# A change to a kernel

A Trainium2 kernel in raw Bass. Each change is traced through the code before it is run; then its result is given, and at the end why.

## The inputs

From the reference program:

~~~python
D_MODEL = 2048
BATCH = 1
SEQ = 256
DEPTH = 2
N_A_LAYERS = DEPTH // 2
N_B_LAYERS = DEPTH - N_A_LAYERS
EPS = 1e-6
GLA_HEADS = 4
GLA_DK = D_MODEL // 2
GLA_DV = D_MODEL
GLA_HK = GLA_DK // GLA_HEADS
GLA_HV = GLA_DV // GLA_HEADS
GLA_GATE_RANK = 16
GLA_GATE_TAU = 16.0
GLA_CHUNK = 64
GLA_IN = 2 * GLA_DK + 2 * GLA_DV + GLA_GATE_RANK
DIFF_HEAD_DIM = 128
DIFF_HEADS = D_MODEL // (2 * DIFF_HEAD_DIM)
DIFF_VDIM = 2 * DIFF_HEAD_DIM
DIFF_QK = DIFF_HEADS * 2 * DIFF_HEAD_DIM
DIFF_V = DIFF_HEADS * DIFF_VDIM
Q_BLOCK = 128
D_FF = -(-8 * D_MODEL // (3 * 256)) * 256
kernel_name = "yoco_gla_diffattn_hybrid"
_drawn_inputs = setup_inputs
def setup_inputs(seed: int = 0) -> dict:
    key = jax.random.key(seed)
    ks = jax.random.split(key, 24)
    f32 = jnp.float32
    def w(k, shape, fan_in):
        return jax.random.normal(k, shape, f32) * (fan_in ** -0.5)
    def gain(k, shape):
        return 1.0 + 0.02 * jax.random.normal(k, shape, f32)
    return {
        "x": jax.random.normal(ks[0], (BATCH, SEQ, D_MODEL), f32),
        "gla_attn_norm": gain(ks[1], (N_A_LAYERS, D_MODEL)),
        "gla_w_in": w(ks[2], (N_A_LAYERS, D_MODEL, GLA_IN), D_MODEL),
        "gla_w_alpha2": w(ks[3], (N_A_LAYERS, GLA_GATE_RANK, GLA_DK), GLA_GATE_RANK),
        "gla_b_alpha": 0.1 * jax.random.normal(ks[4], (N_A_LAYERS, GLA_DK), f32),
        "gla_head_norm": gain(ks[5], (N_A_LAYERS, GLA_HV)),
        "gla_w_out": w(ks[6], (N_A_LAYERS, GLA_DV, D_MODEL), GLA_DV),
        "kv_norm": gain(ks[7], (D_MODEL,)),
        "w_kv": w(ks[8], (D_MODEL, DIFF_QK + DIFF_V), D_MODEL),
        "k_norm": gain(ks[9], (DIFF_HEAD_DIM,)),
        "diff_attn_norm": gain(ks[10], (N_B_LAYERS, D_MODEL)),
        "diff_w_q": w(ks[11], (N_B_LAYERS, D_MODEL, DIFF_QK), D_MODEL),
        "diff_q_norm": gain(ks[12], (N_B_LAYERS, DIFF_HEAD_DIM)),
        "diff_lambda_q1": 0.1 * jax.random.normal(ks[13], (N_B_LAYERS, DIFF_HEAD_DIM), f32),
        "diff_lambda_k1": 0.1 * jax.random.normal(ks[14], (N_B_LAYERS, DIFF_HEAD_DIM), f32),
        "diff_lambda_q2": 0.1 * jax.random.normal(ks[15], (N_B_LAYERS, DIFF_HEAD_DIM), f32),
        "diff_lambda_k2": 0.1 * jax.random.normal(ks[16], (N_B_LAYERS, DIFF_HEAD_DIM), f32),
        "diff_head_norm": gain(ks[17], (N_B_LAYERS, DIFF_VDIM)),
        "diff_w_out": w(ks[18], (N_B_LAYERS, DIFF_V, D_MODEL), DIFF_V),
        "ffn_norm": gain(ks[19], (DEPTH, D_MODEL)),
        "ffn_w_in": w(ks[20], (DEPTH, D_MODEL, 2 * D_FF), D_MODEL),
        "ffn_w_out": w(ks[21], (DEPTH, D_FF, D_MODEL), D_FF),
    }
def setup_inputs(seed=0):
    import zlib
    import numpy as np
    out = dict(_drawn_inputs(seed))
    spreads = {}
    factors = {'gla_head_norm': 3.921,
     'kv_norm': 4.338,
     'k_norm': 5.731,
     'diff_attn_norm': 6.477,
     'diff_q_norm': 6.87,
     'diff_lambda_q1': 64.0,
     'diff_lambda_k1': 30.572,
     'diff_head_norm': 29.309,
     'ffn_norm': 2.838}
    for name, (base, spread) in spreads.items():
        noise = np.random.default_rng([zlib.crc32(name.encode()), seed]).standard_normal(out[name].shape)
        drawn = base * np.exp(spread * noise) if base else spread * noise
        out[name] = __import__('jax').numpy.asarray(drawn.astype(out[name].dtype))
    for name, factor in factors.items():
        out[name] = (out[name] * factor).astype(out[name].dtype)
    return out
~~~

## The kernel

This version passes the check below. Parts that the changes do not touch are left out, as marked.

~~~python
import math
from contextlib import ExitStack
import numpy as np
import concourse.bass as bass
from concourse import mybir
F32 = mybir.dt.float32
F32R = mybir.dt.float32r
U32 = mybir.dt.uint32
ACT = mybir.ActivationFunctionType
ALU = mybir.AluOpType
AX_X = mybir.AxisListType.X
P = 128
D = 2048
S = 256
TB = S // P
CB = 512
KT = D // P
EPS = 1e-6
H_G, DK, DV, RANK, CHUNK = 4, D // 2, D, 16, 64
HK, HV = DK // H_G, DV // H_G
# ... lines 21 to 24 left out
LAMBDA_INIT = 0.8 - 0.6 * math.exp(-0.3 * 1)
F = -(-8 * D // (3 * 256)) * 256
PAIRS = F // CB
# ... lines 28 to 33 left out
UB = KT // UNIT_KT
UBF = FKT // UNIT_KT
G_BLOCKS, O_BLOCKS, FI_BLOCKS, D_BLOCKS = 12, D // CB, 2 * PAIRS, 12
# ... lines 37 to 41 left out
    UNIT0[_name], BLOCK0[_name] = _u, _b
    _u, _b = _u + _blocks * _units, _b + _blocks
UNITS = _u
# ... lines 45 to 51 stand in the diff
    order += [("probs", 3, False)]
    order += [("diff_o", 2, True), ("diff_o", 3, True), ("diff_x", 3, True)]
    pair, split = {}, {}
    for n, (name, j, is_split) in enumerate(order):
# ... lines 56 to 59 left out
PAIR, SPLIT = transpose_jobs()
TURN_UNIT = {("gla_qk", n): UNIT0["gla_in"] + UB * (n + 1) + 1 for n in range(4)}
TURN_UNIT.update({("gla_o", n): UNIT0["gla_in"] + UB * (9 + n) + 3 for n in range(2)})
TURN_UNIT.update({("gla_x", n): UNIT0["gla_out"] + UB * (n + 1) + 1 for n in range(3)})
TURN_UNIT.update({("ffn0_x", n): UNIT0["ffn_out0"] + UBF * (n + 1) + 1 for n in range(3)})
TURN_UNIT.update({("diff_k", n): UNIT0["diff_in"] + UB * (n + 1) + 1 for n in range(4)})
TURN_UNIT.update({("diff_o", n): UNIT0["diff_in"] + UB * (9 + n) + 4 for n in range(2)})
TURN_UNIT.update({("diff_x", n): UNIT0["diff_out"] + UB * (n + 1) + 1 for n in range(3)})
# ... lines 68 to 73 stand in the diff
GAIN["diff_head"] = GAIN["q"] + 1
GAIN_ROWS = GAIN["diff_head"] + 2 * HD // P
# ... lines 76 to 84 stand in the diff
    same = (i // CHUNK) == (c // CHUNK)
    out = np.zeros((P, C_COLS), np.float32)
    out[:, C_IDENT:C_IDENT + P] = i == c
    out[:, C_MASK:C_MASK + P] = same & (i <= c)
    for tb in range(TB):
        e = out[:, C_DECAY + tb * E_COLS:C_DECAY + (tb + 1) * E_COLS]
        e[:, 0:P] = (same & (i <= c)) / TAU
# ... lines 92 to 98 stand in the diff
          ffn_w_out, const_in, out):
    with ExitStack() as ctx:
        def sb(name, shape, dt=F32, stack=ctx):
            return stack.enter_context(nc.sbuf_tensor(name, shape, dt))
        def sem(name):
            return ctx.enter_context(nc.semaphore(name))
# ... lines 105 to 111 left out
        xT = sb("xT", [P, 2, KT, S], F32R)
        raw = sb("raw", [P, SLOTS, UNIT_KT, CB])
        w_hi = sb("w_hi", [P, SLOTS, UNIT_KT, CB], F32R)
        w_lo = sb("w_lo", [P, SLOTS, UNIT_KT, CB], F32R)
# ... lines 116 to 122 stand in the diff
        x_sq = sb("x_sq", [P, TB, 4])
        x_ss = sb("x_ss", [P, TB])
        x_ms = sb("x_ms", [P, TB])
# ... lines 126 to 135 left out
        neg_lam = sb("neg_lam", [P, 1])
        row_max = sb("row_max", [P, 4])
        neg_max = sb("neg_max", [P, 4])
# ... lines 139 to 144 stand in the diff
            a_raw = sb("a_raw", [P, KT, RANK], F32, s1)
            a_w = sb("a_w", [P, KT, 2 * RANK], F32R, s1)
            a_T = sb("a_T", [2 * RANK, S], F32, s1)
            w_gate = sb("w_gate", [2 * RANK, DK], F32, s1)
            lam_rows = sb("lam_rows", [P, 4, HD], F32, s1)
            with ExitStack() as s2:
                g_q = sb("g_q", [P, FT, S], F32, s2)
                g_k = sb("g_k", [P, FT, S], F32, s2)
# ... lines 153 to 155 left out
                q_far = sb("q_far", [P, FT, P], F32, s2)
            place("gap_g", 0, s1)
            g_oT = sb("g_oT", [P, 2, KT, S], F32R, s1)
# ... lines 159 to 164 stand in the diff
            d_at = sb("d_at", [P, H_D, 3, P], F32, s1)
            d_v = sb("d_v", [P, 2, TB, CB], F32, s1)
            probs = sb("probs", [P, 2, 3 * P], F32, s1)
            place("gap_d", 0, s1)
            with ExitStack() as s2:
                xT_q = sb("xT_q", [P, 2, KT, S], F32R, s2)
            d_oT = sb("d_oT", [P, 2, KT, S], F32R, s1)
        acc = [[ctx.enter_context(nc.psum_tensor(f"acc{p}{tb}", [P, CB], F32)) for tb in range(TB)] for p in range(2)]
# ... lines 173 to 179 stand in the diff
        lo_done = sem("lo_done")
        unit_used = sem("unit_used")
        evacuated = [sem(f"evacuated{p}") for p in range(2)]
# ... lines 183 to 187 left out
        tables_in = sem("tables_in")
# ... lines 189 to 221 left out
        g_rstd_ready = sem("g_rstd_ready")
# ... lines 223 to 225 left out
        probs_ready = sem("probs_ready")
        out_done = sem("out_done")
        h_squares = sem("h_squares")
# ... lines 229 to 234 stand in the diff
        turn_lo = sem("turn_lo")
        k_turned = sem("k_turned")
        def block_end(phase, b, units=UB):
# ... lines 238 to 242 left out
        def landing(buffer):
            return buffer.rearrange("q a n -> q (a n)").rearrange("q (s b k t) -> q s b k t", s=P // SQ, b=TB, t=SQ)
        squares_in = leaving(scratch[:, :])
        squares_at = landing(tok[:, :, :])
# ... lines 247 to 257 stand in the diff
            return hT[:, part, bass.ds(4 * n, 4), tb * P:(tb + 1) * P].rearrange("q k (s t) -> q k s t", t=SQ)
        block = ctx.enter_context(nc.Block())
        @block.sync
        def _(sp):
            def load_gain(name, vec, done):
                rows = vec.rearrange("(r p) -> r p", p=P)
                sp.dma_start(gain_rows[GAIN[name]:GAIN[name] + rows.shape[0], :], rows).then_inc(done, 16)
            sp.dma_start(ident, const_in[:, C_IDENT:C_IDENT + P]).then_inc(ident_in, 16)
            load_gain("attn", attn_norm[0], attn_gain_in)
            tokens_in = x_in[0].rearrange("(t p) n -> p t n", p=P)
            def load_tables():
                for name, vec in (("ffn0", ffn_norm[0]), ("kv", kv_norm), ("diff", diff_norm[0]), ("ffn1", ffn_norm[1]),
# ... lines 270 to 276 stand in the diff
                sp.dma_start(raw[:, slot, :, :], src).then_inc(raw_in[slot], 16)
            all_moves = [(g, s) for g in range(P // SQ) for s in range(P // SQ)]
            def move_squares(layer, n, at):
                moves = all_moves[MOVES_BESIDE * (at - MOVE_UNIT):][:MOVES_BESIDE] if at >= MOVE_UNIT else []
                if at == MOVE_UNIT:
                    sp.wait_ge(h_squares, TB * PAIRS * layer + TB * (n + 1))
                for g, s in moves:
                    sp.dma_start(squares_at[g * SQ:(g + 1) * SQ, s], squares_in[s * SQ:(s + 1) * SQ, g]).then_inc(h_moved, 16)
            def move_turned(u):
                for (name, n), at in TURN_UNIT.items():
                    first = MOVES_BESIDE * (u - at - TURN_MOVE)
                    if first == 0:
                        sp.wait_ge(turn_squares, TB * (TURN[name, n] + 1))
# ... lines 290 to 296 stand in the diff
                            sp.dma_start(dst[g * SQ:(g + 1) * SQ, s], src[s * SQ:(s + 1) * SQ, g]).then_inc(turn_moved, 16)
            def load_block(phase, b, w, col, units=UB):
                rows = w.rearrange("(u j p) n -> u p j n", j=UNIT_KT, p=P)
                for k in range(units):
# ... lines 301 to 304 left out
                    load(u % SLOTS, u, rows[k, :, :, col:col + CB], u // SLOTS)
                    if u < 3:
                        g = u + 1
                        sp.dma_start(x[:, :, g * CB:(g + 1) * CB], tokens_in[:, :, g * CB:(g + 1) * CB]).then_inc(x_in_sem[g], 16)
                    if u == SLOTS - 1:
                        load_tables()
            def load_pair(phase, w, i, layer=None):
                rows = w.rearrange("(u j p) (c n) -> u p j c n", j=UNIT_KT, p=P, n=CB)
                for half in range(2):
                    for k in range(UB):
                        at = half * UB + k
                        if layer is not None:
                            move_squares(layer, i - 1, at)
                        else:
                            move_turned(UNIT0[phase] + at)
                        load(at % SLOTS, UNIT0[phase] + 2 * UB * i + at, rows[k, :, :, half * PAIRS + i, :], None)
            def load_ffn(layer):
                load_pair(f"ffn_in{layer}", ffn_w_in[layer], 0)
                with sp.Fori(1, PAIRS) as i:
                    load_pair(f"ffn_in{layer}", ffn_w_in[layer], i, layer)
                for b in range(O_BLOCKS):
                    load_block(f"ffn_out{layer}", b, ffn_w_out[layer], b * CB, UBF)
            cols = [DK, DK + CB, 0, CB] + [2 * DK + DV + j * CB for j in range(4)] + [2 * DK + j * CB for j in range(4)]
# ... lines 328 to 343 left out
            for b in range(O_BLOCKS):
                for tb in range(TB):
                    sp.wait_ge(evacuated[b % 2], evac_count("ffn_out1", b) - 1 + tb)
                    sp.dma_start(tokens[:, tb, b * CB:(b + 1) * CB], x[:, tb, b * CB:(b + 1) * CB]).then_inc(out_done, 16)
            sp.wait_ge(out_done, 16 * O_BLOCKS * TB)
        @block.gpsimd
        def _(pool):
# ... lines 351 to 361 left out
            def factor(dst, mean, sums, n, length, done):
                nonlocal steps
                steps += 1
                nc.gpsimd.tensor_scalar(mean[:, 0:n], sums[:, 0:n], 1.0 / length, EPS, ALU.mult, ALU.add).then_inc(pool_step, 1)
                pool.wait_ge(pool_step, steps)
                nc.gpsimd.tensor_tensor(dst[:, 0:n], mean[:, 0:n], neg_half[:, 0:n], ALU.pow).then_inc(done, 1)
# ... lines 368 to 375 left out
            for n in range(8):
# ... lines 377 to 382 left out
                nc.gpsimd.tensor_tensor(g_rstd[:, :].rearrange("p (t g) -> p t g", t=TB),
                                        g_inv[:, :].rearrange("p (t g) -> p t g", t=TB),
                                        rstd[:, :].unsqueeze(2).broadcast_to([P, TB, 4]), ALU.mult).then_inc(g_rstd_ready, 1)
# ... lines 386 to 391 left out
        def _(pe):
            def unit(src, kt, n_kt, p, slot, u):
                pe.wait_ge(lo_done, u + 1)
                for j in range(UNIT_KT):
                    for tb in range(TB):
# ... lines 397 to 400 left out
                        last = nc.tensor.matmul(acc[p][tb][:, :], lo, w_hi[:, slot, j, :], start=False,
                                                stop=(kt + j == n_kt - 1))
                last.then_inc(unit_used, 1)
            def transposes(pair, half, tiles):
                if not isinstance(pair, int) or pair > 0:
                    pe.wait_ge(t_free[half], pair)
                for n, tile in enumerate(tiles):
                    last = nc.tensor.transpose(tps[half][:, n * P:(n + 1) * P], tile, ident)
                last.then_inc(t_done[half], 1)
            def transpose_block(pair, src, col=0):
                for half in range(2):
                    transposes(pair, half, [src[:, tb, col + (2 * half + k) * P:col + (2 * half + k + 1) * P]
                                            for k in range(2) for tb in range(TB)])
            def taken(name, b):
                for half in range(2):
                    pe.wait_ge(t_free[half], PAIR[name, b] + 1)
# ... lines 417 to 427 left out
            def gate_low():
                pe.wait_ge(a_lo_done, 1)
                pe.wait_ge(gains_ready, 2)
                for kt in range(KT):
                    for part in range(2):
                        last = nc.tensor.matmul(side[0][0:2 * RANK, 0:S], a_w[:, kt, :], xT[:, part, kt, :],
                                                start=(kt == 0 and part == 0), stop=(kt == KT - 1 and part == 1))
                last.then_inc(a_done, 1)
            def gate_full(n):
# ... lines 437 to 442 left out
                nc.tensor.matmul(side[n % 2][:, :], a_T[:, tb * P:(tb + 1) * P], w_gate[:, half * CB:(half + 1) * CB],
                                 start=True, stop=True).then_inc(z_done, 1)
            def decay_sums(ft, tb):
# ... lines 446 to 458 stand in the diff
                out_ = side[0]
                for tb in range(TB):
# ... lines 461 to 469 left out
                for k in range(2):
                    last = nc.tensor.matmul(out_[:, 3 * P:4 * P], k_far[:, 2 * h + k, :], q_far[:, 2 * h + k, :],
                                            start=(k == 0), stop=(k == 1))
                last.then_inc(at_done, 1)
# ... lines 474 to 482 left out
            def gla_o_turn(h):
                pe.wait_ge(o_tok, h + 1)
                transpose_block(PAIR["gla_o", h], tok)
# ... lines 486 to 542 left out
            def ffn_pair(layer, i, jobs):
                phase = f"ffn_in{layer}"
                for half in range(2):
                    for k in range(UB):
# ... lines 547 to 549 left out
                        at = half * UB + k
# ... lines 551 to 568 left out
            def scores(h):
# ... lines 570 to 573 left out
                if h % 2 == 0:
                    for half in range(2):
                        pe.wait_ge(t_free[half], PAIR["diff_q", h // 2] + 1)
                for c in range(2):
                    nc.tensor.matmul(side[0][:, c * P:(c + 1) * P], d_q[:, 2 * h + c, 0:P], d_k[:, 2 * h + c, 0:P],
                                     start=True, stop=True)
                    last = nc.tensor.matmul(side[1][:, c * S:(c + 1) * S], d_q[:, 2 * h + c, P:S], d_k[:, 2 * h + c, :],
                                            start=True, stop=True)
                last.then_inc(s_done, 1)
# ... lines 583 to 586 left out
            def diff_output(n):
# ... lines 588 to 592 left out
                for half in range(2):
                    pe.wait_ge(t_free[half], PAIR["probs", n] + 1)
                for e in range(2):
                    h, cols = 2 * n + e, slice(e * S, (e + 1) * S)
                    nc.tensor.matmul(side[0][:, cols], d_at[:, h, 2, :], d_v[:, n % 2, 0, cols], start=True, stop=True)
                    nc.tensor.matmul(side[1][:, cols], d_at[:, h, 0, :], d_v[:, n % 2, 0, cols], start=True, stop=False)
                    last = nc.tensor.matmul(side[1][:, cols], d_at[:, h, 1, :], d_v[:, n % 2, 1, cols], start=False, stop=True)
                last.then_inc(o_done, 1)
            def diff_o_turn(n):
                pe.wait_ge(o_tok, H_G + n + 1)
                transpose_block(PAIR["diff_o", n], tok)
            for b in range(D_BLOCKS):
                for k in range(UB):
# ... lines 606 to 609 left out
                    if b == 0 and k == 0:
                        turn_taken("ffn0_x", 2)
                    if b == 0 and k == 2:
                        turn_x("ffn_out0", 3, "ffn0_x")
                    if b == 0 and k == 6:
                        taken("ffn0_x", 3)
                    if 6 <= b <= 9 and k == (5 if b < 9 else 3):
                        probs_turn(b - 6)
                    if 5 <= b <= 8 and k == (4 if b < 6 else 3):
                        pe.wait_ge(evacuated[(b - 1) % 2], evac_count("diff_in", b - 1))
# ... lines 620 to 633 stand in the diff
                if b == 0 and k == 1:
                    diff_output(3)
                if b == 0 and k == 4:
# ... lines 637 to 640 left out
        def _(act):
            act.dma_start(x[:, :, 0:CB], x_in[0].rearrange("(t p) n -> p t n", p=P)[:, :, 0:CB]).then_inc(x_in_sem[0], 16)
            def split(slot, u, rounds):
# ... lines 644 to 646 left out
                nc.scalar.activation(w_hi[:, slot, :, :], raw[:, slot, :, :], ACT.Copy).then_inc(hi_done, 1)
# ... lines 648 to 650 left out
            def gained(half, pair, dst, kt, gain):
                act.wait_ge(t_done[half], pair + 1)
                for e in range(2):
                    last = nc.scalar.activation(dst[:, 0, kt + e, :], tps[half][:, e * S:(e + 1) * S], ACT.Copy,
                                                scale=gains[:, gain[e]:gain[e] + 1])
                last.then_inc(t_hi[half], 1)
            def gained_block(name, n, dst, gain_of):
                for half in range(2):
                    kt = 4 * n + 2 * half
                    gained(half, PAIR[name, n], dst, kt, [gain_of(kt), gain_of(kt + 1)])
            def moved(name, n):
                act.wait_ge(turn_moved, 16 * MOVES * (TURN[name, n] + 1))
            def turned_high(name, n, dst, gain_of):
# ... lines 664 to 670 stand in the diff
            last_square = []
            def square_sum(dst, src, done):
                if last_square:
                    act.wait_ge(*last_square[-1])
                nc.scalar.activation(junk[:, 0:src.shape[1]], src, ACT.Square, accum_out=dst).then_inc(done, 1)
                squares[done] += 1
                last_square.append((done, squares[done]))
            def x_squares(phase, b):
# ... lines 679 to 682 left out
                for tb in range(TB):
                    square_sum(x_sq[:, tb, b:b + 1], x[:, tb, b * CB:(b + 1) * CB], x_sq_done)
            def block_out(phase, b, dst, func=ACT.Copy):
                act.wait_ge(unit_used, block_end(phase, b))
                for tb in range(TB):
                    nc.scalar.activation(dst(tb), acc[b % 2][tb][:, :], func, scale=rstd[:, tb:tb + 1]).then_inc(evacuated[b % 2], 1)
            act.wait_ge(gains_t, 1)
            nc.scalar.activation(gains[:, 0:KT], side[0][:, 0:KT], ACT.Copy).then_inc(gains_ready, 1)
            act.wait_ge(gains_ready, 1)
            def gains_out():
                act.wait_ge(gains_t, 2)
                nc.scalar.activation(gains[:, KT:GAIN_ROWS], side[0][:, KT:GAIN_ROWS], ACT.Copy)
                nc.scalar.activation(gains[:, GAIN["q_scaled"]:GAIN["q_scaled"] + 1], side[0][:, GAIN["q"]:GAIN["q"] + 1],
                                     ACT.Copy, scale=HD ** -0.5)
                nc.scalar.activation(gains[:, GAIN["diff_head_scaled"]:GAIN["diff_head_scaled"] + 2],
                                     side[0][:, GAIN["diff_head"]:GAIN["diff_head"] + 2], ACT.Copy,
                                     scale=1.0 - LAMBDA_INIT).then_inc(gains_ready, 1)
# ... lines 700 to 705 left out
            def gate_log1p(tb):
# ... lines 707 to 711 left out
                nc.scalar.activation(scratch[:, :], scratch[:, :], ACT.Exp, scale=-1.0).then_inc(act_step, 1)
                act.wait_ge(act_step, 2 * tb + 2)
                nc.scalar.activation(scratch[:, :], scratch[:, :], ACT.Ln, bias=1.0).then_inc(z_ln, 1)
            def decays(ft):
                for tb in range(TB):
# ... lines 717 to 723 left out
                    nc.scalar.activation(scratch[:, tb * CB + E_COLS:tb * CB + E_COLS + P], side[tb][:, 0:P], ACT.Exp,
                                         scale=-1.0).then_inc(e_exp, 1)
# ... lines 726 to 737 left out
            for b in range(G_BLOCKS):
                for k in range(UB):
# ... lines 740 to 745 left out
                    if b == 0 and k == 5:
                        act.wait_ge(gate_in, 16)
                        nc.scalar.activation(a_w[:, :, 0:RANK], a_raw[:, :, :], ACT.Copy).then_inc(a_hi_done, 1)
                    if k == 0 and 1 <= b <= 4:
                        if b == 1:
                            act.wait_ge(rstd_ready, 1)
                        else:
                            act.wait_ge(turn_squares, TB * (TURN["gla_qk", b - 2] + 1))
# ... lines 754 to 758 left out
                    if b == 1 and k == 2:
                        act.wait_ge(a_done, 1)
                        nc.scalar.activation(a_T[:, :], side[0][0:2 * RANK, 0:S], ACT.Copy).then_inc(a_T_ready, 1)
# ... lines 762 to 795 left out
            def h_high(layer, n):
                act.wait_ge(h_moved, 16 * MOVES * PAIRS * layer + 16 * MOVES * (n + 1))
                for tb in range(TB):
                    nc.scalar.activation(hidden(0, n, tb), turned(tb), ACT.Copy).then_inc(h_hi, 1)
            def ffn_pair(layer, i, jobs):
                phase = f"ffn_in{layer}"
                for half in range(2):
                    for k in range(UB):
                        jobs(half, k)
                        if half == 1 and k == 0:
                            act.wait_ge(unit_used, UNIT0[phase] + UB + 2 * UB * i)
                            act.wait_ge(evacuated[1], TB * (BLOCK0[phase] // 2) + TB * i)
                            for tb in range(TB):
                                nc.scalar.activation(scratch[:, tb * CB:(tb + 1) * CB], acc[0][tb][:, :], ACT.Silu,
                                                     scale=rstd[:, tb:tb + 1]).then_inc(evacuated[0], 1)
                        at = half * UB + k
# ... lines 812 to 832 left out
            ffn(0, "gla_out", "gla_x", "ffn0", "ffn0_x", "kv", 2)
            def row_exps(h):
                act.wait_ge(s_max, h + 1)
                for c in range(4):
                    cols = slice(c * S, (c + 1) * S) if c < 2 else slice(2 * S + (c - 2) * P, 2 * S + (c - 1) * P)
                    last = nc.scalar.activation(scratch[:, cols], scratch[:, cols], ACT.Exp, bias=neg_max[:, c:c + 1],
                                                accum_out=row_sum[:, c:c + 1])
                last.then_inc(s_exp, 1)
            def probs_out(n):
                for half in range(2):
                    act.wait_ge(t_done[half], PAIR["probs", n] + 1)
                    nc.scalar.activation(d_at[:, 2 * n + half, :, :], tps[half][:, 0:3 * P], ACT.Copy).then_inc(t_free[half], 1)
            def diff_o_squares(n):
# ... lines 846 to 848 left out
                for tb in range(TB):
                    for e in range(2):
                        square_sum(o_sq[:, 2 * tb + e:2 * tb + e + 1], side[tb][:, e * S:(e + 1) * S], o_sq_done)
            def diff_o_gain(kt):
                return GAIN["diff_head_scaled"] + kt % 2
            def k_out(n):
                moved("diff_k", n)
                for tb in range(TB):
# ... lines 857 to 862 stand in the diff
                block_out("diff_in", 8 + n, lambda tb: d_v[:, n % 2, tb, :])
            def qk_squares(n):
# ... lines 865 to 870 left out
                for g in range(8):
# ... lines 872 to 874 left out
                    nc.scalar.activation(junk[:, cols], acc[n % 2][tb][:, cols], ACT.Square, scale=rstd[:, tb:tb + 1],
                                         accum_out=g_sq[:, g:g + 1]).then_inc(g_sq_done, 1)
            for b in range(D_BLOCKS):
                for k in range(UB):
                    if b == 0 and k == 1:
                        x_squares("ffn_out0", 3)
                    if b == 0 and k == 3:
                        gained_block("ffn0_x", 3, xT, lambda kt: GAIN["kv"] + kt)
# ... lines 883 to 894 left out
                    if 5 <= b <= 8 and k == (5 if b < 6 else 3):
                        j, gain = b - 5, GAIN["q_scaled"]
                        for half in range(2):
                            act.wait_ge(t_done[half], PAIR["diff_q", j] + 1)
                            nc.scalar.activation(d_q[:, 4 * j + 2 * half:4 * j + 2 * half + 2, :], tps[half][:, :], ACT.Copy,
                                                 scale=gains[:, gain:gain + 1]).then_inc(t_free[half], 1)
                    if 10 <= b and k == 4:
# ... lines 902 to 909 stand in the diff
            def diff_tail(b, k):
                if b == 0 and k == 0:
# ... lines 912 to 914 left out
                if b == 0 and k == 4:
                    gained_block("diff_o", 3, d_oT, diff_o_gain)
# ... lines 917 to 919 left out
        def _(dve):
# ... lines 921 to 926 left out
            def split(slot, u):
                dve.wait_ge(hi_done, u + 1)
                nc.vector.tensor_tensor(w_lo[:, slot, :, :], raw[:, slot, :, :], w_hi[:, slot, :, :].bitcast(F32),
                                        ALU.subtract).then_inc(lo_done, 1)
# ... lines 931 to 933 left out
            def gained(half, n_split, dst, kt, gain):
                dve.wait_ge(t_hi[half], n_split + 1)
                for e in range(2):
                    last = nc.vector.scalar_tensor_tensor(
                        dst[:, 1, kt + e, :], tps[half][:, e * S:(e + 1) * S], gains[:, gain[e]:gain[e] + 1],
                        dst[:, 0, kt + e, :].bitcast(F32), ALU.mult, ALU.subtract)
                last.then_inc(t_free[half], 1)
            def gained_block(name, n, dst, gain_of):
                for half in range(2):
                    kt = 4 * n + 2 * half
                    gained(half, SPLIT[name, n], dst, kt, [gain_of(kt), gain_of(kt + 1)])
            def turn(src, dst):
                for tb in range(TB):
                    nc.vector.transpose(dst[:, :, tb, :, :].rearrange("q g k t -> q k g t"),
                                        src(tb).rearrange("q (k g t) -> q k g t", g=P // SQ, t=SQ)).then_inc(turn_squares, 1)
            def turned_low(name, n, dst, gain_of):
                dve.wait_ge(turn_hi, TURN_SPLIT[name, n] + 1)
                for k in range(4):
# ... lines 952 to 958 stand in the diff
            def x_sum(n):
                dve.wait_ge(x_sq_done, 4 * TB * (n + 1))
                nc.vector.tensor_reduce(x_ss[:, :], x_sq[:, :, :], AX_X, ALU.add).then_inc(x_ss_done, 1)
            def x_add(phase, b, units):
                dve.wait_ge(unit_used, block_end(phase, b, units))
                for tb in range(TB):
                    cols = x[:, tb, b * CB:(b + 1) * CB]
                    nc.vector.tensor_tensor(cols, acc[b % 2][tb][:, :], cols, ALU.add).then_inc(evacuated[b % 2], 1)
            def x_low(n):
                gained(n % 2, n // 2, xT, 2 * n, [GAIN["attn"] + 2 * n, GAIN["attn"] + 2 * n + 1])
# ... lines 969 to 972 left out
            def gate_out(n):
                tb, cols = n // 2, slice(n % 2 * CB, (n % 2 + 1) * CB)
# ... lines 975 to 978 left out
                nc.vector.scalar_tensor_tensor(log_a[:, tb, cols], side[n % 2][:, :], rstd[:, tb:tb + 1],
                                               log_a[:, 1, cols], ALU.mult, ALU.add).then_inc(z_out, 1)
            def log_sigmoid(tb):
                dve.wait_ge(z_ln, tb + 1)
                nc.vector.scalar_tensor_tensor(log_a[:, tb, :], log_a[:, tb, :], 0.0, scratch[:, :],
                                               ALU.min, ALU.subtract).then_inc(z_free, 2)
            def decay_products(ft):
                scale = HK ** -0.5
                for tb in range(TB):
                    dve.wait_ge(e_exp, TB * ft + tb + 1)
                    e = scratch[:, tb * CB:tb * CB + E_COLS + P]
                    to_here, to_end, across, inverse = e[:, 0:P], e[:, P:P + CHUNK], e[:, P + CHUNK:E_COLS], e[:, E_COLS:]
                    q, k = (t[:, ft, tb * P:(tb + 1) * P] for t in (g_q, g_k))
                    if tb == 0:
                        nc.vector.tensor_tensor(k_far[:, ft, :], k, across, ALU.mult)
                    else:
                        nc.vector.scalar_tensor_tensor(q_far[:, ft, :], q, scale, across, ALU.mult, ALU.mult)
                    link(nc.vector.tensor_tensor(k_next[:, ft, tb, :], k[:, 0:CHUNK], to_end, ALU.mult))
                    nc.vector.scalar_tensor_tensor(q, q, scale, to_here, ALU.mult, ALU.mult)
                    nc.vector.tensor_tensor(k, k, inverse, ALU.mult).then_inc(e_used, 1)
# ... lines 999 to 1005 stand in the diff
                    nc.vector.tensor_copy(g_at[0:CHUNK, h, tb, CHUNK:P],
                                          side[0][0:CHUNK, 2 * P + tb * CHUNK:2 * P + (tb + 1) * CHUNK])
# ... lines 1008 to 1011 left out
            def gla_o_out(h):
                if h == 0:
                    dve.wait_ge(gains_ready, 2)
                if h == 3:
                    tok_is_free(PAIR["gla_o", 2])
                dve.wait_ge(o_rstd_ready, h + 1)
                for tb in range(TB):
                    last = nc.vector.scalar_tensor_tensor(tok[:, tb, :], side[tb][:, :], o_rstd[:, tb:tb + 1],
                                                          g_r[:, tb, h * HV:(h + 1) * HV], ALU.mult, ALU.mult)
                last.then_inc(o_tok, 1)
                if h < 2:
                    dve.wait_ge(o_tok, h + 1)
                    turn(lambda tb: tok[:, tb, :], squares_in)
            def gla_o_gain(kt):
                return GAIN["gla_head"] + kt % (HV // P)
            def gla_qk_in(n):
                dve.wait_ge(turn_moved, 16 * MOVES * (TURN["gla_qk", n] + 1))
                dst, ft = (g_k, g_k, g_q, g_q)[n], 4 * (n % 2)
                for tb in range(TB):
                    out_ = dst[:, ft:ft + 4, tb * P:(tb + 1) * P].rearrange("q k (s t) -> q k s t", t=SQ)
                    last = nc.vector.tensor_copy(out_, turned(tb, qk_at))
                link(last)
            for b in range(G_BLOCKS):
                for k in range(UB):
                    if b == 0 and k < 4:
                        x_low(k + 4)
                    if b == 0 and k == 6:
                        dve.wait_ge(a_hi_done, 1)
                        nc.vector.tensor_tensor(a_w[:, :, RANK:2 * RANK], a_raw[:, :, :], a_w[:, :, 0:RANK].bitcast(F32),
                                                ALU.subtract).then_inc(a_lo_done, 1)
# ... lines 1042 to 1096 left out
            def h_out(layer, n):
# ... lines 1098 to 1100 left out
                for tb in range(TB):
                    nc.vector.scalar_tensor_tensor(tok[:, tb, :], acc[1][tb][:, :], rstd[:, tb:tb + 1],
                                                   scratch[:, tb * CB:(tb + 1) * CB], ALU.mult, ALU.mult).then_inc(evacuated[1], 1)
# ... lines 1104 to 1107 left out
            def h_low(layer, n):
                dve.wait_ge(h_hi, TB * PAIRS * layer + TB * (n + 1))
                for tb in range(TB):
                    nc.vector.tensor_tensor(hidden(1, n, tb), turned(tb), hidden(0, n, tb).bitcast(F32),
                                            ALU.subtract).then_inc(h_lo, 1)
                dve.wait_ge(h_lo, TB * PAIRS * layer + TB * (n + 1))
            def ffn_pair(layer, i, jobs):
                phase = f"ffn_in{layer}"
                for half in range(2):
                    for k in range(UB):
                        jobs(half, k)
                        at = half * UB + k
                        split(at % SLOTS, UNIT0[phase] + SLOTS + at + 2 * UB * i)
            def ffn(layer, before_phase, x_name, gain, next_name, next_gain, n_sum):
                def first(half, k):
                    if half == 0 and k == 0:
                        x_add(before_phase, 3, UB)
                    if half == 0 and k == 1:
                        turned_low(x_name, 2, xT, lambda kt: GAIN[gain] + kt)
                    if half == 0 and k == 3:
                        gained_block(x_name, 3, xT, lambda kt: GAIN[gain] + kt)
# ... lines 1129 to 1144 left out
            ffn(0, "gla_out", "gla_x", "ffn0", "ffn0_x", "kv", 1)
            def qk_norm(n):
                dve.wait_ge(g_rstd_ready, n + 1)
                if n >= 5:
                    tok_is_free(PAIR["diff_q", n - 5])
                for tb in range(TB):
                    nc.vector.tensor_tensor(tok[:, tb, :].rearrange("p (g d) -> p g d", d=HD),
                                            acc[n % 2][tb][:, :].rearrange("p (g d) -> p g d", d=HD),
                                            g_rstd[:, 4 * tb:4 * tb + 4].unsqueeze(2).broadcast_to([P, 4, HD]),
                                            ALU.mult).then_inc(evacuated[n % 2], 1)
                if n < 4:
                    dve.wait_ge(evacuated[n % 2], evac_count("diff_in", n))
# ... lines 1157 to 1162 stand in the diff
                s0 = scratch[:, 2 * S:2 * S + 2 * P].rearrange("p (c n) -> p c n", c=2)
                if h:
                    dve.wait_ge(probs_ready, h)
                dve.wait_ge(s_done, h + 1)
                nc.vector.scalar_tensor_tensor(s1, dist.unsqueeze(1).broadcast_to([P, 2, S]), slope,
                                               side[1][:, :].rearrange("p (c n) -> p c n", c=2), ALU.mult, ALU.add)
                link(nc.vector.scalar_tensor_tensor(s0, dist[:, P:S].unsqueeze(1).broadcast_to([P, 2, P]), slope,
                                                    side[0][:, 0:2 * P].rearrange("p (c n) -> p c n", c=2), ALU.mult, ALU.add))
                nc.vector.tensor_reduce(row_max[:, 0:2], s1, AX_X, ALU.max)
                link(nc.vector.tensor_reduce(row_max[:, 2:4], s0, AX_X, ALU.max))
                nc.vector.tensor_scalar(neg_max[:, :], row_max[:, :], -1.0, None, ALU.mult).then_inc(s_max, 1)
                dve.wait_ge(s_exp, h + 1)
                link(nc.vector.reciprocal(row_inv[:, :], row_sum[:, :]))
                link(nc.vector.tensor_scalar(row_inv[:, 1:4:2], row_inv[:, 1:4:2], neg_lam[:, 0:1], None, ALU.mult))
                if h >= 2:
                    dve.wait_ge(t_done[h % 2], PAIR["probs", h // 2 - 1] + 1)
                p1, p0 = probs[:, h % 2, 0:S], probs[:, h % 2, S:3 * P]
                nc.vector.tensor_scalar(p1, s1[:, 0, :], row_inv[:, 0:1], None, ALU.mult)
                link(nc.vector.tensor_scalar(p0, s0[:, 0, :], row_inv[:, 2:3], None, ALU.mult))
                nc.vector.scalar_tensor_tensor(p1, s1[:, 1, :], row_inv[:, 1:2], p1, ALU.mult, ALU.add)
                nc.vector.scalar_tensor_tensor(p0, s0[:, 1, :], row_inv[:, 3:4], p0, ALU.mult, ALU.add).then_inc(probs_ready, 1)
            def diff_o_out(n):
                if n == 0:
                    tok_is_free(PAIR["diff_q", 3])
                if n == 3:
                    tok_is_free(PAIR["diff_o", 2])
                dve.wait_ge(o_rstd_ready, H_G + n + 1)
                for tb in range(TB):
                    last = nc.vector.tensor_tensor(tok[:, tb, :].rearrange("p (e n) -> p e n", e=2),
                                                   side[tb][:, :].rearrange("p (e n) -> p e n", e=2),
                                                   o_rstd[:, 2 * tb:2 * tb + 2].unsqueeze(2).broadcast_to([P, 2, S]), ALU.mult)
                last.then_inc(o_tok, 1)
                if n < 2:
                    dve.wait_ge(o_tok, H_G + n + 1)
                    turn(lambda tb: tok[:, tb, :], squares_in)
            def diff_o_gain(kt):
                return GAIN["diff_head_scaled"] + kt % 2
            for b in range(D_BLOCKS):
                for k in range(UB):
                    if b == 0 and k == 0:
                        x_add("ffn_out0", 3, UBF)
                    if b == 0 and k == 3:
                        gained_block("ffn0_x", 3, xT, lambda kt: GAIN["kv"] + kt)
# ... lines 1206 to 1211 left out
                    if 10 <= b and k == 4:
                        turned_low("diff_o", b - 10, d_oT, diff_o_gain)
                    if 9 <= b and k == 4:
# ... lines 1215 to 1222 stand in the diff
            def diff_tail(b, k):
                if b == 0 and k == 2:
                    diff_o_out(3)
                if b == 0 and k == 4:
                    gained_block("diff_o", 3, d_oT, diff_o_gain)
# ... lines 1228 to 1233 left out
def kernel(**inputs):
# ... lines 1235 to 1238 left out
    for name in _INS + ["const"]:
        a = constants() if name == "const" else np.ascontiguousarray(inputs[name])
        arrays[f"in_{name}"] = a
        args.append(nc.dram_tensor(f"in_{name}", a.shape, mybir.dt.from_np(a.dtype), kind="ExternalInput").ap())
    out = nc.dram_tensor("out_x", (1, S, D), F32, kind="ExternalOutput").ap()
# ... lines 1244 to 1246 left out
~~~

## The check

Each version is built for the chip and then run in the instruction-level simulator with its race detector on. The run must end, and the outputs must be finite and agree with the reference within bounds. A version can fail by a data race, a semaphore race, a deadlock, NaN or inf, wrong values, a read of memory that it has not written, or a refusal by the build. The simulator fills memory that was never written with NaN and refuses most reads of bytes that still belong to an earlier tile. The race detector takes semaphore waits and drains, with what follows from them, as order. Queue order serves between TensorE's matmuls and transposes, except in the row-tile case below; on another engine it does not order a compute instruction's write after an earlier compute instruction's read, whatever the distance. It also counts as data races, when nothing orders them, two engines on one PSUM bank and 32-partition quadrant, reads included; two matmuls from different row tiles of one tiling mode into one bank and quadrant; and two Pool instructions in which different Q7 cores both read or both write the same 16 partitions, the cores being counted from each operand's start partition. A wait on an engine's compute instruction covers its earlier compute instructions. Most reads of SBUF or PSUM bytes last written under another tensor's name are refused, padding included.

## Change 1, to the kernel above

~~~diff
--- before.py
+++ after.py
@@ -45,7 +45,6 @@
 def transpose_jobs():
     order = [("x", g, True) for g in range(4)]
     order += [("gla_o", 2, True), ("gla_o", 3, True), ("gla_x", 3, True), ("ffn0_x", 3, True)]
-    order += [("x_q", n, True) for n in range(4)]
     order += [("diff_q", 0, False)]
     for n in range(1, 4):
         order += [("diff_q", n, False), ("probs", n - 1, False)]
@@ -68,6 +67,8 @@
 TURN = {job: n for n, job in enumerate(TURN_UNIT)}
 TURN_SPLIT = {job: n for n, job in enumerate(job for job in TURN_UNIT if job[0] not in ("gla_qk", "diff_k"))}
 TURN_MOVE = 8
+XQ_SPOT = [(2, 6), (3, 6), (0, 5), (0, 7)]
+XQ_ORDER = [2, 3, 0, 1]
 GAIN = {"attn": 0, "ffn0": KT, "kv": 2 * KT, "diff": 3 * KT, "ffn1": 4 * KT, "gla_head": 5 * KT}
 GAIN["k"] = GAIN["gla_head"] + HV // P
 GAIN["q"] = GAIN["k"] + 1
@@ -76,9 +77,9 @@
 GAIN["q_scaled"] = GAIN_ROWS
 GAIN["diff_head_scaled"] = GAIN_ROWS + 1
 GAIN_COLS = GAIN_ROWS + 3
-C_IDENT, C_MASK, C_DECAY, C_DIST = 0, P, 2 * P, 2 * P + TB * 320
-C_COLS = C_DIST + S
 E_COLS = P + CHUNK + P
+C_IDENT, C_DIST, C_MASK, C_DECAY = 0, P, P + S, 2 * P + S
+C_COLS = C_DECAY + TB * E_COLS
 def constants():
     i = np.arange(P)[:, None]
     c = np.arange(P)[None, :]
@@ -92,7 +93,7 @@
         e[:, P:P + CHUNK] = ((i < CHUNK) & (i > c[:, :CHUNK])) / TAU
         e[:, P + CHUNK:] = ((i > c) if tb == 0 else (i <= c)) / TAU
     q, k = P + i, np.arange(S)[None, :]
-    out[:, C_DIST:] = np.where(q >= k, (k - q).astype(np.float32), np.float32(-1e37))
+    out[:, C_DIST:C_DIST + S] = np.where(q >= k, (k - q).astype(np.float32), np.float32(-1e37))
     return out
 def trunk(nc, x_in, attn_norm, gla_w_in, w_alpha2, b_alpha, gla_head_norm, gla_w_out, kv_norm, w_kv, k_norm,
           diff_norm, diff_w_q, q_norm, lq1, lk1, lq2, lk2, diff_head_norm, diff_w_out, ffn_norm, ffn_w_in,
@@ -116,7 +117,7 @@
         tok = sb("tok", [P, TB, CB])
         scratch = sb("scratch", [P, TB * CB])
         junk = sb("junk", [P, CB])
-        const = sb("const", [P, C_COLS])
+        const = sb("const", [P, C_MASK])
         gain_rows = sb("gain_rows", [GAIN_ROWS, P])
         gains = sb("gains", [P, GAIN_COLS])
         neg_half = sb("neg_half", [P, 8])
@@ -139,6 +140,7 @@
         row_sum = sb("row_sum", [P, 4])
         row_inv = sb("row_inv", [P, 4])
         with ExitStack() as s1:
+            tables = sb("tables", [P, C_COLS - C_MASK], F32, s1)
             g_at = sb("g_at", [P, H_G, 3, P], F32, s1)
             g_r = sb("g_r", [P, TB, DV], F32, s1)
             g_v = sb("g_v", [P, 2, TB, HV], F32, s1)
@@ -159,6 +161,7 @@
         with ExitStack() as s1:
             place("gap_h", 0, s1)
             hT = sb("hT", [P, 2, FKT, S], F32R, s1)
+            x_turned = sb("x_turned", [P, 2, TB, CB], F32, s1)
         with ExitStack() as s1:
             d_q = sb("d_q", [P, 2 * H_D, S], F32, s1)
             d_k = sb("d_k", [P, 2 * H_D, S], F32, s1)
@@ -173,7 +176,7 @@
         tps = [ctx.enter_context(nc.psum_tensor(f"tps{b}", [P, CB], F32)) for b in range(2)]
         side = [ctx.enter_context(nc.psum_tensor(f"side{b}", [P, CB], F32)) for b in range(2)]
         ident = const[:, C_IDENT:C_IDENT + P]
-        mask = const[:, C_MASK:C_MASK + P].bitcast(U32)
+        mask = tables[:, 0:P].bitcast(U32)
         dist = const[:, C_DIST:C_DIST + S]
         raw_in = [sem(f"raw_in{s}") for s in range(SLOTS)]
         hi_done = sem("hi_done")
@@ -229,6 +232,8 @@
         h_moved = sem("h_moved")
         h_hi = sem("h_hi")
         h_lo = sem("h_lo")
+        xq_hi = sem("xq_hi")
+        xq_lo = sem("xq_lo")
         turn_squares = sem("turn_squares")
         turn_moved = sem("turn_moved")
         turn_hi = sem("turn_hi")
@@ -247,11 +252,14 @@
         qk_in = leaving(g_v[:, 0, :, :].rearrange("q a n -> q (a n)"))
         qk_at = landing(g_v[:, 1, :, :])
         k_at = [landing(d_v[:, n, :, :]) for n in range(2)]
+        x_at = [landing(x_turned[:, n, :, :]) for n in range(2)]
+        def landed(name, n):
+            return x_at[n] if name == "ffn0_x" and n < 2 else squares_at
         MOVES = (P // SQ) ** 2
         def turned(tb, at=squares_at):
             return at[:, :, tb, :, :].rearrange("q s k t -> q k s t")
-        def turned_tile(k):
-            return squares_at[:, :, :, k, :].rearrange("q s b t -> q b s t")
+        def turned_tile(k, at):
+            return at[:, :, :, k, :].rearrange("q s b t -> q b s t")
         def tile_of(dst, part, kt):
             return dst[:, part, kt, :].rearrange("q (b s t) -> q b s t", b=TB, t=SQ)
         def hidden(part, n, tb):
@@ -270,7 +278,8 @@
                                   ("gla_head", gla_head_norm[0]), ("k", k_norm), ("q", q_norm[0]),
                                   ("diff_head", diff_head_norm[0])):
                     load_gain(name, vec, gains_in)
-                sp.dma_start(const[:, C_MASK:], const_in[:, C_MASK:]).then_inc(tables_in, 16)
+                sp.dma_start(const[:, C_DIST:], const_in[:, C_DIST:C_MASK]).then_inc(tables_in, 16)
+                sp.dma_start(tables[:, :], const_in[:, C_MASK:]).then_inc(tables_in, 16)
             def load(slot, u, src, rounds):
                 if not isinstance(u, int) or u >= SLOTS:
                     sp.wait_ge(lo_done, u + 1 - SLOTS)
@@ -290,7 +299,7 @@
                         if name == "diff_k" and n >= 2:
                             sp.wait_ge(k_turned, n - 1)
                     if 0 <= first < MOVES:
-                        src, dst = (qk_in, qk_at) if name == "gla_qk" else (squares_in, squares_at)
+                        src, dst = (qk_in, qk_at) if name == "gla_qk" else (squares_in, landed(name, n))
                         if name == "diff_k":
                             dst = k_at[n % 2]
                         for g, s in all_moves[first:first + MOVES_BESIDE]:
@@ -446,13 +455,13 @@
                 n = ft * TB + tb
                 if n == 0:
                     pe.wait_ge(z_free, 4)
-                    pe.wait_ge(tables_in, 16)
+                    pe.wait_ge(tables_in, 32)
                 if n >= 2:
                     pe.wait_ge(e_exp, n - 1)
                 if ft and ft % 2 == 0 and tb == 0:
                     pe.wait_ge(at_free, ft // 2)
                 nc.tensor.matmul(side[tb][:, 0:E_COLS], log_a[:, tb, ft * P:(ft + 1) * P],
-                                 const[:, C_DECAY + tb * E_COLS:C_DECAY + (tb + 1) * E_COLS],
+                                 tables[:, P + tb * E_COLS:P + (tb + 1) * E_COLS],
                                  start=True, stop=True).then_inc(e_done, 1)
             def gla_scores(h):
                 pe.wait_ge(e_used, TB * 2 * (h + 1))
@@ -620,14 +629,12 @@
                         transpose_block(PAIR["diff_q", b - 5], tok)
                     if b == 11 and k == 6:
                         diff_o_turn(2)
-                    if b < 4 and k == 6:
-                        transpose_block(PAIR["x_q", b], x, b * CB)
                     if 5 <= b <= 8 and k == 6:
                         scores(2 * (b - 5))
                     if k == 0:
                         acc_is_free("diff_in", b)
-                    if b == 4 and k == 6:
-                        taken("x_q", 3)
+                    if b == 4 and k == 0:
+                        pe.wait_ge(xq_lo, 4)
                     u = UNIT0["diff_in"] + b * UB + k
                     unit(xT_q if 4 <= b < 8 else xT, 2 * k, KT, b % 2, u % SLOTS, u)
             def diff_tail(b, k):
@@ -664,7 +671,7 @@
                 moved(name, n)
                 for k in range(4):
                     kt = 4 * n + k
-                    last = nc.scalar.activation(tile_of(dst, 0, kt), turned_tile(k), ACT.Copy,
+                    last = nc.scalar.activation(tile_of(dst, 0, kt), turned_tile(k, landed(name, n)), ACT.Copy,
                                                 scale=gains[:, gain_of(kt):gain_of(kt) + 1])
                 last.then_inc(turn_hi, 1)
             squares = {x_sq_done: 0, o_sq_done: 0}
@@ -857,6 +864,15 @@
                     dst = d_k[:, 4 * n:4 * n + 4, tb * P:(tb + 1) * P].rearrange("q k (s t) -> q k s t", t=SQ)
                     last = nc.scalar.activation(dst, turned(tb, k_at[n % 2]), ACT.Copy, scale=gains[:, GAIN["k"]:GAIN["k"] + 1])
                 last.then_inc(k_turned, 1)
+            def xq_high(n):
+                for k in range(4):
+                    kt = 4 * n + k
+                    gain = gains[:, GAIN["diff"] + kt:GAIN["diff"] + kt + 1]
+                    if n < 3:
+                        last = nc.scalar.activation(tile_of(xT_q, 0, kt), turned_tile(k, landed("ffn0_x", n)), ACT.Copy, scale=gain)
+                    else:
+                        last = nc.scalar.activation(xT_q[:, 0, kt, :], tps[k // 2][:, k % 2 * S:(k % 2 + 1) * S], ACT.Copy, scale=gain)
+                last.then_inc(xq_hi, 1)
             def diff_v_out(n):
                 if n >= 2:
                     act.wait_ge(o_done, H_G + n - 1)
@@ -902,8 +918,9 @@
                         turned_high("diff_o", b - 10, d_oT, diff_o_gain)
                     if b == 11 and k == 7:
                         gained_block("diff_o", 2, d_oT, diff_o_gain)
-                    if b < 4 and k == 7:
-                        gained_block("x_q", b, xT_q, lambda kt: GAIN["diff"] + kt)
+                    for n in range(4):
+                        if (b, k) == XQ_SPOT[n]:
+                            xq_high(n)
                     if 5 <= b <= 8 and k == 6:
                         row_exps(2 * (b - 5))
                     split_ahead(UNIT0["diff_in"] + b * UB + k)
@@ -952,7 +969,7 @@
                     kt = 4 * n + k
                     for tb in range(TB):
                         last = nc.vector.scalar_tensor_tensor(
-                            tile_of(dst, 1, kt)[:, tb], turned_tile(k)[:, tb], gains[:, gain_of(kt):gain_of(kt) + 1],
+                            tile_of(dst, 1, kt)[:, tb], turned_tile(k, landed(name, n))[:, tb], gains[:, gain_of(kt):gain_of(kt) + 1],
                             tile_of(dst, 0, kt)[:, tb].bitcast(F32), ALU.mult, ALU.subtract)
                 last.then_inc(turn_lo, 1)
                 dve.wait_ge(turn_lo, TURN_SPLIT[name, n] + 1)
@@ -999,7 +1016,7 @@
             def scores_out(h):
                 dve.wait_ge(at_done, h + 1)
                 dve.wait_ge(cleared, 2)
-                dve.wait_ge(tables_in, 16)
+                dve.wait_ge(tables_in, 32)
                 nc.vector.copy_predicated(g_at[:, h, 0, :], mask, side[0][:, 0:P])
                 link(nc.vector.copy_predicated(g_at[:, h, 1, :], mask, side[0][:, P:2 * P]))
                 for tb in range(TB):
@@ -1157,6 +1174,22 @@
                     if n:
                         dve.wait_ge(turn_moved, 16 * MOVES * (TURN["diff_k", n - 1] + 1))
                     turn(lambda tb: tok[:, tb, :], squares_in)
+            def xq_low(n):
+                dve.wait_ge(xq_hi, XQ_ORDER.index(n) + 1)
+                for k in range(4):
+                    kt = 4 * n + k
+                    gain = gains[:, GAIN["diff"] + kt:GAIN["diff"] + kt + 1]
+                    if n < 3:
+                        for tb in range(TB):
+                            last = nc.vector.scalar_tensor_tensor(
+                                tile_of(xT_q, 1, kt)[:, tb], turned_tile(k, landed("ffn0_x", n))[:, tb], gain,
+                                tile_of(xT_q, 0, kt)[:, tb].bitcast(F32), ALU.mult, ALU.subtract)
+                    else:
+                        last = nc.vector.scalar_tensor_tensor(
+                            xT_q[:, 1, kt, :], tps[k // 2][:, k % 2 * S:(k % 2 + 1) * S], gain,
+                            xT_q[:, 0, kt, :].bitcast(F32), ALU.mult, ALU.subtract)
+                last.then_inc(xq_lo, 1)
+                dve.wait_ge(xq_lo, XQ_ORDER.index(n) + 1)
             def softmax(h):
                 slope = 2.0 ** (-8.0 * (h + 1) / H_D)
                 s1 = scratch[:, 0:2 * S].rearrange("p (c n) -> p c n", c=2)
@@ -1215,8 +1248,9 @@
                         diff_o_out(b - 9)
                     if b == 11 and k == 7:
                         gained_block("diff_o", 2, d_oT, diff_o_gain)
-                    if b < 4 and k == 7:
-                        gained_block("x_q", b, xT_q, lambda kt: GAIN["diff"] + kt)
+                    for n in range(4):
+                        if (b, k) == XQ_SPOT[n]:
+                            xq_low(n)
                     if 5 <= b <= 8 and k == 6:
                         softmax(2 * (b - 5))
                     split_ahead(UNIT0["diff_in"] + b * UB + k)
~~~

### Trace

1. Hunks in order.
 - `order` loses four `x_q` jobs, which shifts the `PAIR`/`SPLIT` numbers after `ffn0_x` 3.
 - `XQ_SPOT` and `XQ_ORDER` are new.
 - The constant columns are reordered, and `dist` is written with an end bound.
 - `const` shrinks to `C_MASK` columns. `tables` is new in the GLA stack. `x_turned` is new after `hT`. `mask` moves to `tables`.
 - Semaphores `xq_hi` and `xq_lo` are new, as are `x_at` and `landed`; `turned_tile` takes a view.
 - The constant load becomes two DMAs on `tables_in`, and two waits become 32.
 - The turn moves pick `landed(name, n)`.
 - PE drops the `x_q` transposes and `taken("x_q", 3)`, and gains `pe.wait_ge(xq_lo, 4)` at b=4, k=0.
 - ACT gains `xq_high`, DVE gains `xq_low`, and the `x_q` gained blocks go.

2. Constants. `E_COLS` = 320, `C_DIST` = 128, `C_MASK` = 384, `C_DECAY` = 512, `C_COLS` = 512+640 = 1152. `const` has 384 columns: the identity in 0..127 and `dist` in 128..383, and the load `const_in[:, C_DIST:C_MASK]` is 256 wide on both sides. `tables` is 768 wide: the mask in 0..127, decay from 128. `tables[:, P + tb * E_COLS:...]` ends at 128+640 = 768. All columns match.

3. Can `tables_in` be met early? Two DMAs add 32, and both printed waits (`decay_sums` and `scores_out`) ask for 32, the full sum. `softmax` reads `dist` on DVE after its own `scores_out` wait. Closed for the printed waits.

4. Space. Four slots fit the lines `u < 3` and `u == SLOTS - 1`. Bytes per partition: `x` 16384, `xT` 32768, `raw`/`w_hi`/`w_lo` 49152, `tok` 4096, `scratch` 4096, `junk` 2048, `const` 1536, `gain_rows` 512, `gains` 364, sum 110956. `hT` is 2*44*256*4 = 90112 and `x_turned` 8192. Together that is 209260, against about 208 KiB usable by the Trainium skill's SBUF page (224 KiB less 16 KiB scratch). About 3,500 bytes remain for the small [P, n] tensors and the gaps. Small tensors of 4 to 32 bytes each take less than 1 KB. The body of `place` is left out, so the total cannot be closed exactly. `const` gave back 3072 bytes here, and `tables` adds the same 3072 in the GLA stack, leaving that phase's sum unchanged.

5. Does the diffattn stack overwrite `x_turned` before its reads at (2,6) and (3,6)? From the common base, `x_turned` is at 90112..98304 past `gap_h`. `d_q` 16384, `d_k` 16384, `d_at` 12288, `d_v` 8192, `probs` 3072 end at 56320; `xT_q` takes 32768 and ends at 89088 plus `gap_d`. Without a large `gap_d` nothing reaches 90112. The gap sizes are not printed; the printed sizes leave the buffer clear.

6. Who writes `x_turned`? `ffn0_x` 0 and 1 move during `ffn_out0`, at units 22*(n+1)+1+8 onward, through `landed`. `turned_high` reads after `moved(name, n)`, and `turned_low` follows `turn_hi`. Both use the same `landed`, so the ordinary `xT` path reads the right place. `landing` takes a [P, TB, CB] view in both cases. `diff_x`, `gla_x` and `diff_o` stay on `squares_at`. The later ACT reads in `xq_high` follow ACT's earlier `moved` wait. Written, under its own name, before any read.

7. Does `tok` still hold `ffn0_x` 2 at (0,5)? It lands in `tok` in the last `ffn_out0` block. The next writer of `tok` is `qk_norm(0)`, which needs K block 0 complete, hence b=1. DVE's own earlier reads are covered by `dve.wait_ge(xq_lo, ...)`, and ACT's read by `dve.wait_ge(xq_hi, 1)` at (0,5). Write after read is ordered on both sides. `qk_norm(0)` feeds `scratch`, then `d_v`, leaving `x_turned` alone.

8. Semaphore values. Spots in time order are n=2 (0,5), n=3 (0,7), n=0 (2,6), n=1 (3,6). `XQ_ORDER.index` gives 0, 1, 2, 3, so DVE waits `xq_hi` 1, 2, 3, 4 and `xq_lo` likewise. One incrementer each. PE waits 4. No double meeting.

9. `ffn0_x` 3 stays in `tps` until (0,7). Layout: half 0 holds kt 12, 13 and half 1 kt 14, 15, each 256 columns. `tps[k // 2][:, k % 2 * S:...]` matches `gained`.
 Does ACT's read at (0,7) collide with DVE's `gained_block("ffn0_x", 3, ...)` at (0,3)? The Trainium skill's PSUM page counts two readers of one bank and quadrant as a collision, and `xq_high` has no wait of its own. PE at (0,6) runs `taken("ffn0_x", 3)`, which needs DVE's `t_free`, and only then does unit 6 signal `unit_used`. ACT at (0,6) runs `split_ahead` after its jobs. DVE's analogous call takes the unit `SLOTS` ahead, so unit 10 reuses slot 2 of unit 6, and `w_hi` cannot be overwritten until unit 6 is used. The wait lies in left-out lines of `split`; with it, ACT at (0,7) follows the DVE reads. The spot (0,7) is the first that gets this.
 DVE's second read follows `xq_hi` 2, so it does not meet ACT.

10. Next PE write into `tps`: `diff_q` 0 at b=5. Its `t_free` wait is already met by the (0,3) block, so it does not cover the (0,7) reads. `pe.wait_ge(xq_lo, 4)` at b=4 does, for DVE directly and for ACT through `xq_hi`. The removed `t_free`, `t_hi` and `t_done` increments and the renumbered `PAIR`/`SPLIT` come from the same `order`, so counts stay aligned.

11. `xT_q` overlays old `hT` bytes. The first write at (0,5) on ACT follows `x_squares("ffn_out0", 3)` at (0,1), behind the final `x_add`, itself behind `unit_used` of the last `ffn_out0` unit. All `hT` reads are over. Each xT_q column kt 0..15, both parts, is written once, before PE's b=4.

12. Deadlock? At (3,6) DVE needs only ACT's (3,6), whose earlier splits need PE units up to about (3,5). PE reaches (4,0) without anything later than unit (4,0)'s split, done at (3,4). No cycle.

13. Operands. The ACT and DVE calls have the shapes of `turned_high`, `turned_low` and `gained`, with one PSUM input at most. Gains `GAIN["diff"]` were filled by `gains_out` long before. The input is the same `x` after `ffn0`, with the diff gain as before.

14. Weighing. No printed fault is found. The riskiest access is ACT's `tps` read at (0,7), closed by `taken("ffn0_x", 3)` and the slot reuse behind `unit_used`. Remaining doubt lies in the gaps and the tight SBUF sum. The forecast is a pass.

Verdict before the run: it passes the check (chance of passing: 79 in 100).

### Result

The version passed the check. It also gave the right result on a Trainium2 chip.

## Why change 1 passed

A near version failed with a data race:

~~~text
RaceCondition: Single-core race (core 0)
WRITE(tok) without proper synchronization with prior op READ(tok) which is DVE instruction #719, but this WRITE is only synchronized with DVE instructions through #718.
Prior Instruction I-12252 : DVE TensorScalarPtr wait:S[xq_hi]>=1 out=[dt.float32r@xT_q_set+6144:[[8192, 128], [1, 128]]] in=[dt.float32@tok_set:[[1024, 128], [256, 4], [1, 32]], dt.float32@gains_set+56:[[91, 128], [1, 1]], dt.float32@xT_q_set+2048:[[8192, 128], [1, 128]]] op0=AluOpType.mult reverse0=False op1=AluOpType.subtract reverse1=False apply_transpose=False is_tensor_scalar_addr=False is_scalar_tensor_tensor=True is_tensor_tensor_scan=False negate_second_output=False 
[cut]
~~~

From that version to this one:

~~~diff
--- before.py
+++ after.py
@@ -1190,4 +1190,5 @@
                             xT_q[:, 0, kt, :].bitcast(F32), ALU.mult, ALU.subtract)
                 last.then_inc(xq_lo, 1)
+                dve.wait_ge(xq_lo, XQ_ORDER.index(n) + 1)
             def softmax(h):
                 slope = 2.0 ** (-8.0 * (h + 1) / H_D)
~~~

The place most easily broken is `tok`. `ffn0_x` 2 still lies there, because `landed` gives `x_turned` only for n < 2, and `xq_low(2)` reads it on DVE at spot (0, 5). The next printed writer is `qk_norm(0)`, also on DVE. The deciding rule is the check's: outside TensorE, queue order does not order a compute instruction's write after an earlier compute instruction's read, whatever the distance. What orders this pair is the last line of `xq_low`, `dve.wait_ge(xq_lo, XQ_ORDER.index(n) + 1)`: for n = 2 it waits for 1, the increment on that call's last instruction, and a wait on one instruction covers the earlier ones.

The near version lacks only that line. Its message names the reader: DVE #719 waits `S[xq_hi]>=1`, reads `tok` and writes `xT_q` at element 6144, which is part 1 (4096) plus kt 8 (2048), so the first instruction of `xq_low(2)`. The write was synchronized only through #718, one short. The writer is cut off; it is likely `qk_norm(0)`. ACT's read of the same bytes was already ordered, since `xq_low` starts by waiting on `xq_hi`. What the near version gives on a chip is not run.

The trace in hindsight. The forecast was right. Step 7 decided it: it asked who overwrites `tok` after (0, 5) and closed the DVE read with the `xq_lo` wait, the very line the near version lacks, and the ACT read with `xq_hi`. Step 9 rested on left-out lines of `split`, as it said, and on those of `split_ahead`, which it did not say; step 4 inferred four slots and could not total the small tensors; step 5 lacked the gap sizes; step 7 placed `qk_norm(0)` at b=1 without its printed call. The pass settles that the build found space, that `x_turned` still holds its bytes when read, and that the checker saw no bank conflict at (0, 7). The correct chip run adds a right result there.

To carry over. When a change adds a later read of a reused buffer on the same non-TensorE engine that next overwrites it, find the completion wait between that read and the write; here, if the cut-off writer is `qk_norm(0)`, queue order alone was reported as a race.
